# A change to a kernel

A Trainium2 kernel in raw Bass. Each change is traced through the code before it is run; then its result is given, and at the end why.

## The inputs

From the reference program:

~~~python
D_MODEL = 1024
BATCH = 1
SEQ = 512
DEPTH = 2
DEC_BATCH = 8
DEC_SEQ = 16
PAST_LEN = 512
CHUNK = 64
QBLOCK = 128
N_A = DEPTH // 2
N_B = DEPTH - N_A
H_A = 4
DK_A = D_MODEL // 2 // H_A
DV_A = D_MODEL // H_A
KD_A = H_A * DK_A
VD_A = H_A * DV_A
GATE_RANK = 16
GATE_TAU = 16.0
IN_A = 2 * KD_A + 2 * VD_A + GATE_RANK
H_B = 8
NOPE = 128
ROPE = 64
V_B = D_MODEL // H_B
VD_B = H_B * V_B
Q_LORA = 384
KV_LORA = 256
IN_B = Q_LORA + VD_B
ROPE_BASE = 10000.0
EPS = 1e-6
kernel_name = "yoco_gla_mla_streaming_step"
_drawn_inputs = setup_inputs
def setup_inputs(seed: int = 0) -> dict:
    key = jax.random.key(seed)
    ks = jax.random.split(key, 24)
    f32 = jnp.float32
    def w(k, shape, fan_in):
        return jax.random.normal(k, shape, f32) * (fan_in ** -0.5)
    def g(k, shape):
        return 1.0 + 0.05 * jax.random.normal(k, shape, f32)
    return {
        "x_prompt": jax.random.normal(ks[0], (BATCH, SEQ, D_MODEL), f32),
        "x_sample": jax.random.normal(ks[1], (DEC_BATCH, DEC_SEQ, D_MODEL), f32),
        "state_gla": jax.random.normal(ks[2], (N_A, DEC_BATCH, H_A, DK_A, DV_A), f32),
        "cache_ckv": jax.random.normal(ks[3], (DEC_BATCH, PAST_LEN, KV_LORA), f32),
        "cache_krope": jax.random.normal(ks[4], (DEC_BATCH, PAST_LEN, ROPE), f32),
        "a_norm_pre": g(ks[5], (N_A, D_MODEL)),
        "a_w_in": w(ks[6], (N_A, D_MODEL, IN_A), D_MODEL),
        "a_w_gate2": w(ks[7], (N_A, GATE_RANK, KD_A), GATE_RANK),
        "a_b_gate": 0.1 * jax.random.normal(ks[8], (N_A, KD_A), f32),
        "a_head_norm": g(ks[9], (N_A, VD_A)),
        "a_w_out": w(ks[10], (N_A, VD_A, D_MODEL), VD_A),
        "a_norm_post": g(ks[11], (N_A, D_MODEL)),
        "kv_norm": g(ks[12], (D_MODEL,)),
        "kv_w_down": w(ks[13], (D_MODEL, KV_LORA + ROPE), D_MODEL),
        "kv_latent_norm": g(ks[14], (KV_LORA,)),
        "kv_w_uk": w(ks[15], (KV_LORA, H_B * NOPE), KV_LORA),
        "kv_w_uv": w(ks[16], (KV_LORA, VD_B), KV_LORA),
        "b_norm_pre": g(ks[17], (N_B, D_MODEL)),
        "b_w_in": w(ks[18], (N_B, D_MODEL, IN_B), D_MODEL),
        "b_q_norm": g(ks[19], (N_B, Q_LORA)),
        "b_w_uq": w(ks[20], (N_B, Q_LORA, H_B * (NOPE + ROPE)), Q_LORA),
        "b_w_out": w(ks[21], (N_B, VD_B, D_MODEL), VD_B),
        "b_norm_post": g(ks[22], (N_B, D_MODEL)),
    }
def setup_inputs(seed=0):
    import zlib
    import numpy as np
    out = dict(_drawn_inputs(seed))
    spreads = {}
    factors = {}
    for name, (base, spread) in spreads.items():
        noise = np.random.default_rng([zlib.crc32(name.encode()), seed]).standard_normal(out[name].shape)
        drawn = base * np.exp(spread * noise) if base else spread * noise
        out[name] = __import__('jax').numpy.asarray(drawn.astype(out[name].dtype))
    for name, factor in factors.items():
        out[name] = (out[name] * factor).astype(out[name].dtype)
    return out
~~~

## The kernel

This version passes the check below. Parts that the changes do not touch are left out, as marked.

~~~python
import concourse.bass as bass
from concourse import mybir
from contextlib import ExitStack
P = 128
D = 1024
KD = D // P
SEQ = 512
SB, SL = 8, 16
PAST = 512
NP = SEQ // P
NT = NP + 1
TOK = NT * P
HALF = TOK // 2
HA, DK, DV = 4, 128, 256
RANK = 16
HB, NOPE, ROPE, VB = 8, 128, 64, 128
RH = ROPE // 2
QL, KL = 384, 256
KQ, KC = QL // P, KL // P
EPS = 1e-6
NEG = -float(2 ** 120)
SCALE = (NOPE + ROPE) ** -0.5
PIECE = 1024
NSTAGE = 4
NBANK = 4
VG = DV + RANK
EARLY_GATE = 2
def columns(sizes):
    out, at = {}, 0
    for name, n in sizes:
        out[name] = (at, at + n)
        at += n
    return out, at
CONST, NCONST = columns((("ident", P), ("mask_p", P), ("mask_s", P), ("parity", 2), ("cos", NT * RH), ("sin", NT * RH)))
CONST_R, NCONST_R = columns((("cum_p", P + 2), ("cum_s", P + 2), ("early", P), ("late", P), ("ones", P), ("others", 2 * P)))
def slabs():
    def halves(w, base, gain):
        return [[(w, k, k + 4, base, 256, gain)] for k in (0, 4)]
    def nope(h):
        return ("b_w_uq", 0, KQ, h * (NOPE + ROPE), NOPE, "b_q_norm"), ("kv_w_uk", 0, KC, h * NOPE, NOPE, None)
    def head(h):
        return *nope(h), ("w_ukT", h, h + 1, 0, KL, None)
    out = {"v0g": [[("v0g", 2 * j, 2 * j + 2, 0, VG, None)] for j in range(KD // 2)]}
    for h in range(HA):
        qk = [[("a_w_in", 0, KD, h * DK, DK, None)], [("a_w_in", 0, KD, (HA + h) * DK, DK, None)]]
        v, g = (halves("a_w_in", base + h * DV, None) for base in (2 * HA * DK, 2 * HA * DK + HA * DV))
        for name, x in ((("g", h), g), (("qk", h), qk)) if h == 0 else ((("qk", h), qk), (("v", h), v), (("g", h), g)):
            out[name] = x
    for s in range(4):
# ... lines 50 to 66 left out
SLABS = slabs()
SLAB_NO = {name: n for n, name in enumerate(SLABS)}
SLAB_AT = {name: n % 2 for name, n in SLAB_NO.items()}
HALF_AT = {name: 0 for name in SLABS}
SLAB_AT["v0g"] = 3
PITCH = {name: 2 * VG if name == "v0g" else PIECE for name in SLABS}
# ... lines 73 to 78 left out
def halves_of(name):
    return {(SLAB_AT[name], HALF_AT[name] + i) for i in range(1 if name[0] in ("uvn", "hd") else 2)}
def slabs_before():
    held, out = {}, {}
    for name in SLABS:
        out[name] = list(dict.fromkeys(held[at] for at in sorted(halves_of(name)) if at in held))
        held.update((at, name) for at in halves_of(name))
    return out
BEFORE = slabs_before()
def steps():
    out = []
    def load(name):
        out.extend(("piece", name, j) for j in range(len(SLABS[name])))
    for k in range(KD):
        out += [("xk", k)]
        if k % 2 == 0:
            out += [("piece", "v0g", k // 2)]
        out += [("xq", k), ("vx", k)]
        if k == KD - 2:
            out += [("gw",)]
    out += [("rq",), ("gf",), ("gfl",)]
    out += [("vg", i) for i in range(3)]
    load(("g", 0))
    out += [("g0", 0), ("glT",), ("const",), ("g0", 1)]
    for t in range(NT):
        out += [("z", t)]
    load(("qk", 0))
    out += [("ln",), ("g0", 2), ("lg", 0), ("lg", 1), ("lgh", 0), ("qp", 0), ("lg", 2), ("lgh", 1), ("lg", 3), ("lgh", 2), ("kp", 0), ("c", 0),
            ("lg", 4), ("lgh", 3), ("c", 1), ("lgh", 4), ("c", 2), ("c", 3), ("c", 4)]
    out += [("lds", 0), ("g0", 3)]
    for h in range(HA):
        last = h + 1 == HA
        if h:
            out += [("e", h), ("qp", h), ("q", h)]
        else:
            out += [("em",), ("k", h)]
        if h:
            out += [("k", h), ("qlo", h), ("klo", h)]
            load(("g", h))
            out += [("v", h)]
        out += [("kT", h)]
        if h:
            out += [("vs", h)]
        else:
            out += [("e", h), ("q", h), ("qlo", h), ("klo", h)]
        out += [("sc", h)]
        if not h:
            load(("qk", h + 1))
            out += [("sclo", h), ("U", h), ("g0", 4), ("Slo", h), ("stp", h)]
        else:
            out += [("sclo", h), ("U", h), ("Slo", h), ("stp", h)]
            load(("wo", "A", 0) if last else ("qk", h + 1))
            out += [("gl", t) for t in range(EARLY_GATE)] if last else [("gt", h), ("gts", h)]
        out += [("os", h), ("Us", h, 0), ("Us", h, 1), ("sts", h)]
        if last:
            out += [("o", h), ("ldr",)]
            for t in range(EARLY_GATE, NT):
                out += [("gl", t), ("oT", t - EARLY_GATE)]
            out += [("oT", t) for t in range(NT - EARLY_GATE, NT)]
            load(("wo", "A", 1))
        else:
            load(("v", h + 1))
            out += [("o", h), ("lds", h + 1)]
    project_out(out, load, "A")
    latent_layer(out, load)
    project_out(out, load, "B")
    return out
# ... lines 146 to 196 left out
def prompt_heads(out, load):
    for h in range(-1, HB):
# ... lines 199 to 212 left out
        elif h == 4:
            out += [("piece", ("wo", "B", 0), 0)]
        elif h == 5:
            out += [("ct", 0), ("cr", 0)]
        elif h == 6:
            out += [("ct", 1), ("cr", 1), ("ss", 0), ("cs", 0)]
def samples(out, load):
    for b in range(SB):
# ... lines 221 to 229 left out
        if b == 4:
            out += [("piece", ("wo", "B", 0), 1)]
        if b in (5, 6):
            out += [("y0", b - 5), ("piece", "uv", b - 5)]
        if b == SB - 1:
            load(("wo", "B", 1))
# ... lines 236 to 238 left out
PARTS = {
    "const": ("sp", "act"), "piece": ("sp", "pool", "act", "dve"), "lds": ("sp",), "sts": ("sp",), "stp": ("sp",), "ldr": ("sp",),
    "och": ("sp",), "y0": ("pe", "act", "dve"), "oy": ("sp",), "keep": ("sp",), "ldk": ("sp",), "yt": ("pe", "act"), "xk": ("act", "dve"), "xq": ("act", "pool"), "vx": ("pe",), "rq": ("pe", "dve", "pool"), "gw": ("act", "dve"),
    "gf": ("dve", "act"), "gfl": ("dve",), "vg": ("act", "dve"), "glT": ("pe", "act"), "g0": ("pe", "act", "dve"), "kp": ("pe", "act"), "em": ("act",), "xT": ("pe", "act", "dve"),
    "z": ("pe", "dve", "act"), "ln": ("act",), "lg": ("dve",), "lgh": ("act", "dve"), "qp": ("pe",), "rs": ("act",), "c": ("pe", "act"), "e": ("act",),
    "q": ("dve", "act"), "k": ("pe", "dve", "act"), "qlo": ("dve",), "klo": ("dve",),
    "v": ("pe", "act", "dve"), "vs": ("pe", "act", "dve"), "kT": ("pe", "act", "dve"), "sc": ("pe", "dve", "act"),
    "sclo": ("dve",), "gt": ("pe", "act", "dve"), "gts": ("pe", "act", "dve"), "U": ("pe", "dve", "act"),
    "Slo": ("dve",), "os": ("pe", "act", "pool", "dve"), "o": ("pe", "act", "pool", "dve"), "Us": ("pe", "dve"),
    "oT": ("pe", "act", "dve"), "y": ("pe", "act", "dve"), "ys": ("pe", "act", "dve"), "r": ("pool", "dve"),
    "rx": ("pool", "dve"), "lc": ("pe", "act", "dve"), "lcn": ("pool", "dve"), "gl": ("pe", "act", "dve"),
    "cn": ("act", "dve"), "cT": ("pe", "act", "dve"), "qa": ("pe", "act", "dve"), "qas": ("pe", "act", "dve"),
    "kq": ("pe", "act", "dve"), "kqs": ("pe", "act", "dve"), "qs": ("pool", "dve"), "gb": ("pe", "act", "dve"),
    "qT": ("pe", "act", "dve"), "qr": ("pe", "dve"), "qrT": ("pe", "act", "dve"), "qn": ("pe", "act", "dve"),
    "N": ("dve",), "Oh": ("act", "dve"), "cx": ("pe", "act", "dve"), "soh": ("act", "dve"), "kh": ("pe", "act", "dve"), "vh": ("pe", "act", "dve"), "qabs": ("pe", "act", "dve"),
    "S": ("pe", "dve", "act"), "T": ("pe", "act", "dve"), "O": ("pe", "dve"), "ct": ("sp", "act", "dve"),
    "cr": ("sp", "act", "pool"), "ss": ("pe", "dve", "act"), "cs": ("sp", "act", "pool"),
    "st": ("pe", "act", "dve"), "sv": ("pe", "dve"), "so": ("pe", "dve"),
}
def parts(step):
    if step == ("xq", 0):
        return ("act",)
    if step == ("qp", 0):
        return ("pe", "act")
    if step == ("k", 0):
        return ("dve", "act")
    if step[0] == "piece" and not any(w[5] for w in SLABS[step[1]][step[2]]):
        return ("sp", "act", "dve")
    return PARTS[step[0]]
LAST_READER = {k: [e for e in p if e in ("act", "dve")][-1] for k, p in PARTS.items() if "pe" in p and len(p) > 1}
LAST_READER.update({k: "dve" for k in ("k", "sc", "U")})
LAST_READER["S"] = LAST_READER["ss"] = "act"
LAST_READER["z"] = LAST_READER["vg"] = "dve"
STEPS = steps()
assert len(set(STEPS)) == len(STEPS)
STAGED = [s for s in STEPS if s[0] in ("piece", "ct", "cr", "cs")]
STAGED_NO = {s: n for n, s in enumerate(STAGED)}
assert [s[1:] for s in STAGED if s[0] == "piece"] == [(name, j) for name, pieces in SLABS.items() for j in range(len(pieces))]
def stage_counts():
    count, out = [0] * NSTAGE, []
    for n, step in enumerate(STAGED):
        windows = SLABS[step[1]][step[2]] if step[0] == "piece" else [("cache", 0, 1)]
        for w, k0, k1, *_ in windows:
            count[n % NSTAGE] += 16 * (k1 - k0 if w == "uq_rope" else 1)
        out.append(count[n % NSTAGE])
    return out
STAGE_COUNT = stage_counts()
def count_parts():
    at = {e: {} for e in ("pe", "act", "dve", "pool")}
    for s in STEPS:
        for e in at.keys() & set(parts(s)):
            at[e][s] = len(at[e]) + 1
    return at
AT = count_parts()
def read_out(step):
    if step in (("qp", 0), ("kp", 0)):
        return "act", *step
    if step[0] in ("yt", "qp"):
        return "dve", {"yt": "r", "qp": "q"}[step[0]], *step[1:]
    return LAST_READER[step[0]], *step
BANKED = [("vg", i) for i in range(3)] + [s for s in STEPS if "pe" in PARTS[s[0]] and s[0] not in ("vx", "rq") and s != ("k", 0)]
BANK_NO = {s: n for n, s in enumerate(BANKED)}
USERS = {"v0g": ("vx", KD - 1), "kvc": ("lc", NT - 1), "ql0": ("qas",), "kq": ("kqs",), "uqr": ("qr", NT - 1), "uv": ("so",)}
for _h in range(HA):
    USERS["qk", _h] = ("k", _h) if _h else ("kp", 0)
    if _h:
        USERS["v", _h] = ("vs", _h)
    USERS["g", _h] = ("g0", NT - 1) if not _h else ("gts", _h) if _h + 1 < HA else ("gl", NT - 1)
for _ph in "AB":
    for _s in range(4):
        USERS["wo", _ph, _s] = ("ys", _ph, _s) if _s < 3 else ("yt", _ph, NT - 1)
for _s in range(4):
    USERS["gb", _s] = ("gb", _s, 1)
for _h in range(HB):
# ... lines 313 to 315 left out
STAT = {}
# ... lines 317 to 321 left out
NSTAT = max(b for _, b in STAT.values())
UNITS = ((3, 0), (2, 1))
KEY_UNITS = ((0, 3), (1, 2))
def program(nc, dram, outs):
    fp32, fp32r = mybir.dt.float32, mybir.dt.float32r
    ALU, ACT, AX = mybir.AluOpType, mybir.ActivationFunctionType, mybir.AxisListType
    MUL, ADD, SUB = ALU.mult, ALU.add, ALU.subtract
    (y_prompt, y_sample, st_prompt, st_sample, ckv_prompt, krope_prompt, ckv_sample, krope_sample) = outs
    kept = nc.dram_tensor("kept_rows", (P, NT, D), fp32, kind="Internal").ap()
# ... lines 331 to 338 left out
    with ctx:
        def sem(name):
            return ctx.enter_context(nc.semaphore(name))
        place = [-(-nc.sbuf_base // 64) * 64]
        def sb(name, shape, dt=fp32):
            size = 2 if dt == mybir.dt.bfloat16 else 4
            for n in shape[1:]:
                size *= n
            at = place[0]
            place[0] += -(-size // 32) * 32
            assert place[0] <= nc.sbuf_usable_end, (name, place[0], nc.sbuf_usable_end)
            return nc.alloc_sbuf_tensor_at(name, shape, dt, offset=at)
        def pair(name, shape):
            return sb(name + "_hi", shape, fp32r), sb(name + "_lo", shape, fp32r)
        def raw(ap):
            return ap.bitcast(fp32)
        def over(ap, n):
            return ap.unsqueeze(2).to_broadcast([ap.shape[0], ap.shape[1], n])
        def times(ap, n):
            return ap.unsqueeze(1).to_broadcast([ap.shape[0], n, ap.shape[1]])
        stage = [sb(f"stage{i}", [P, PIECE]) for i in range(NSTAGE)]
        slab_at = [place[0] + 8 * PIECE * i for i in range(4)]
        slab = {i: pair(f"slab{i}", [P, 2 * PIECE]) for i in range(2)}
        const = sb("const", [P, NCONST])
        const_r = sb("const_r", [P, NCONST_R], fp32r)
        gain = {n: sb("gain_" + n, [P, k]) for n, k in
# ... lines 365 to 372 left out
        rows_at = place[0]
        rows = sb("rows", [P, NT, D])
        gate_at = place[0]
        gate3 = sb("gate3", [P, HA * DK], fp32r)
# ... lines 377 to 438 left out
        thb = sb("thb", [P, TOK])
        flat_rows = rows[:, :, :].rearrange("p t d -> p (t d)")
        qln = flat_rows[:, 0:NT * QL].rearrange("p (t n) -> p t n", n=QL)
        gateT = flat_rows.rearrange("p (h n) -> p h n", n=TOK)
# ... lines 443 to 472 left out
        def put(at, name, shape, dt=fp32):
            place[0] = at
            return sb(name, shape, dt)
# ... lines 476 to 486 left out
        assert place[0] <= block_at[3]
        place[0] = block_at[4]
        slab[2] = pair("slab2", [P, 2 * PIECE])
        assert place[0] <= phase_at
        pb = [ctx.enter_context(nc.psum_tensor(f"bank{i}", [P, 2, 512], fp32)) for i in range(NBANK)]
        flat = [b[:, :, :].rearrange("p a n -> p (a n)") for b in pb]
        def cst(name, p=P):
            a, b = CONST[name]
            return const[0:p, a:b]
        def cst_r(name, p=P):
            a, b = CONST_R[name]
            return const_r[0:p, a:b]
        ident = cst("ident")
        def rotary_to(t, p):
            return qS[p, :, t * P:(t + 1) * P] if t < NP else qS_s[p, :, :, :].rearrange("p b h n -> p h b n")
        def rotary_from(row, t):
            v = row[0:ROPE, :].rearrange("p (h n) -> p h n", n=P)
            return v if t < NP else v.rearrange("p h (b n) -> p h b n", n=SL)
        def first_raw(kind):
            return rows[:, 4 if kind == "qp" else 3, D - TOK:D]
        def first_gate(t):
            return th0[:, t, :] if t < 3 else th1[:, :] if t < 4 else Em[:, 0:DV]
        def late_gate(t):
            return Em[:, t * DV:(t + 1) * DV] if t < EARLY_GATE else th[:, (t - EARLY_GATE) * DV:(t - EARLY_GATE + 1) * DV]
        def latent_to(i, t):
            return cT[i][:, :, t * P:(t + 1) * P] if t < NP else cT_s[i][:, :, :]
        def values_to(g, i, t):
            return vN[:, 4:HB, i, t, :] if g == 0 else vN[:, 0:4, i, t, :]
        def by_stream(x, h):
            return x.rearrange("p k b (h n) -> p k b h n", n=SL)[:, :, :, h, :]
        def S1(name, src=None, t=None):
            a, b = STAT[name]
            src = stat if src is None else src
            return src[:, a:b] if t is None else src[:, a + t:a + t + 1]
        done = {"pe": sem("tensor_done"), "act": sem("scalar_done"), "dve": sem("vector_done"), "pool": sem("gpsimd_done")}
        act_own, dve_own, pool_own = sem("scalar_own"), sem("vector_own"), sem("gpsimd_own")
        consts_in, const_r_in, x_in, gains_in = sem("consts_in"), sem("const_r_in"), [sem(f"x{k}_in") for k in range(KD)], sem("gains_in")
        first_gain_in = sem("first_gain_in")
# ... lines 525 to 528 left out
        def after(eng, who, *step):
            eng.wait_ge(done[who], AT[who][step])
        def before_bank(eng, step):
            n = BANK_NO[step]
            if n >= NBANK:
                after(eng, *read_out(BANKED[n - NBANK]))
            return pb[n % NBANK], flat[n % NBANK]
        def banks(step):
            n = BANK_NO[step] % NBANK
            return pb[n], flat[n]
        def weights(name):
            at = HALF_AT[name] * PIECE
            return [x[:, at:] for x in slab[SLAB_AT[name]]]
        def value(h):
            return vN[:, (h + 4) % HB, :, :, :]
        def spot(n, i):
            _kind, name, j = STAGED[n]
            _w, k0, k1, _c0, cols, _g = SLABS[name][j][i]
            if name == "kq":
                wide = sum(w[4] for w in SLABS[name][j])
                at = sum(w[4] for w in SLABS[name][j][:i])
                return stage[n % NSTAGE][:, 0:(k1 - k0) * wide].rearrange("p (k n) -> p k n", n=wide)[:, :, at:at + cols]
            at = sum((w[2] - w[1]) * w[4] for w in SLABS[name][j][:i])
            return stage[n % NSTAGE][:, at:at + (k1 - k0) * cols].rearrange("p (k n) -> p k n", n=cols)
        def staged_as(kind, step):
            x = stage[STAGED_NO[step] % NSTAGE]
            if kind == "cr":
                return x[:, 0:PAST]
            return x[:, :].rearrange("p (k n) -> p k n", n=PAST if kind == "ct" else KL)
        def used(name, j):
            return sum((w[2] - w[1]) * w[4] for w in SLABS[name][j])
        block = ctx.enter_context(nc.Block())
        @block.sync
        def _(sp):
            def load_stage(n):
                step = STAGED[n]
                if n >= NSTAGE:
                    old = STAGED[n - NSTAGE]
                    after(sp, parts(old)[-1], *old)
                if step[0] != "piece":
                    b, m = step[1], PAST if step[0] == "cr" else KC * PAST
                    source = {"ct": "ckvT", "cr": "kropeT", "cs": "cache_ckv"}[step[0]]
# ... lines 571 to 588 left out
            def load_x(k):
                sp.dma_start(x_raw[:, k, :], dram["xT"][:, k, :]).then_inc(x_in[k], 16)
# ... lines 591 to 593 left out
            for k in range(1, KD):
                load_x(k)
                if k % 2 == 0:
                    load_stage(k // 2)
            sp.dma_start(const[:, :], dram["const"]).then_inc(consts_in, 16)
            sp.dma_start(gate_raw[:, :], dram["gate3"]).then_inc(gate_in, 16)
            for n, g in gain.items():
                if n != "a_norm_pre":
                    sp.dma_start(g[:, :], dram[n]).then_inc(gains_in, 16)
            for step in STEPS:
# ... lines 604 to 606 left out
                if step in STAGED_NO:
                    n = STAGED_NO[step] + NSTAGE
                    if n < len(STAGED):
                        load_stage(n)
                elif kind == "const":
                    sp.dma_start(const_raw[:, :], dram["const_r"]).then_inc(const_r_in, 16)
                elif kind == "lds":
# ... lines 614 to 622 left out
                elif kind == "sts":
                    h = step[1]
                    after(sp, "dve", "Us", h, 1)
                    sp.dma_start(st_sample[0, :, h].rearrange("b k v -> k b v"), st_s[:, :, :]).then_inc(state_out, 16)
                elif kind == "stp":
                    h = step[1]
                    after(sp, "dve", "U", h)
# ... lines 630 to 664 left out
            def link(ins):
                own[0] += 1
                ins.then_inc(pool_own, 1)
                pool.wait_ge(pool_own, own[0])
            def rms(name, width, count, factor=1.0):
                s, r = S1(name), S1(name, stat2)
                link(pool.tensor_scalar(r, s, 1.0 / width, EPS, MUL, ADD))
                if factor == 1.0:
                    return pool.tensor_tensor(r, r, minus_half[:, 0:count], ALU.pow)
                link(pool.tensor_tensor(r, r, minus_half[:, 0:count], ALU.pow))
                return pool.tensor_scalar(r, r, factor, None, MUL)
# ... lines 676 to 747 left out
        def _(act):
            def copy(out, in_):
                return act.activation(out, in_, ACT.Copy)
            act.wait_ge(first_gain_in, 16)
            for step in STEPS:
# ... lines 753 to 758 left out
                bank, row = banks(step) if step in BANK_NO else (None, None)
                if kind == "const":
                    act.wait_ge(const_r_in, 16)
                    last = copy(const_r[:, :], const_raw[:, :])
                elif kind == "piece":
                    _, name, j = step
                    n = STAGED_NO[step]
# ... lines 766 to 779 left out
                elif kind == "gw":
                    act.wait_ge(gate_in, 16)
                    last = copy(gate3[:, :], gate_raw[:, :])
                elif kind == "gf":
                    act.wait_ge(ones_set, 2)
                    last = copy(gl3[:, :, :].rearrange("p t (g n) -> p t g n", n=32)[:, :, 0:2, 0:RANK],
                                glf[:, :, :].unsqueeze(2).to_broadcast([P, NT, 2, RANK]))
                elif kind == "glT":
                    last = copy(glT3[:, :], row[:, 0:TOK])
                elif kind == "vg":
                    act.wait_ge(done["pool"], AT["pool"][("rq",)])
                    for t in range(2 * step[1], min(2 * step[1] + 2, NT)):
                        last = act.activation(vv[0][:, t, :], bank[:, t % 2, 0:DV], ACT.Copy, scale=S1(("rr",), stat2, t))
                elif kind == "g0":
                    t = step[1]
                    if t > 3:
# ... lines 796 to 807 left out
                    v = bank[:, :, 0:2 * (P + 2)].rearrange("p a (h n) -> p a h n", n=P + 2)
                    copy(cumT[:, :, t * P:(t + 1) * P].rearrange("p (a h) n -> p a h n", a=2), v[:, :, :, 0:P])
                    last = copy(decay[:, :, t:t + 1].rearrange("p (a h) n -> p a h n", a=2), v[:, :, :, P:P + 1])
                elif kind == "e":
                    h = step[1]
                    if h:
                        after(act, "dve", "k", h - 1)
                        after(act, "dve", "Us", h - 1, 1)
                    if h == 1:
                        after(act, "dve", "g0", 4)
                    act.activation(Ep[:, :], cumT[:, h, :], ACT.Exp)
                    if h:
                        act.activation(Em[:, :], cumT[:, h, :], ACT.Exp, scale=-1.0)
                    last = act.activation(eB[:, :], decay[:, h, :], ACT.Exp)
                elif kind == "em":
                    after(act, "dve", "g0", 2)
                    last = act.activation(Em[:, :], cumT[:, 0, :], ACT.Exp, scale=-1.0)
                elif kind in ("qp", "kp"):
                    last = copy(first_raw(kind).rearrange("p (a n) -> p a n", a=2), bank[:, :, 0:HALF])
                elif kind == "q":
                    last = copy(qT[0][:, :], tmp[:, :])
                elif kind == "k":
                    last = copy(kT[0][:, :], kt[:, :])
                elif kind == "sc":
                    last = copy(scT[0][:, :], tmp[:, :])
                elif kind == "v":
                    for t in range(NP):
                        last = act.activation(vv[0][:, t, :], row[:, t * DV:(t + 1) * DV], ACT.Copy, scale=S1(("rr",), stat2, t))
                elif kind == "gl":
                    t = step[1]
                    if t < EARLY_GATE:
                        after(act, "dve", "k", HA - 1)
                    else:
                        after(act, "dve", "Slo", HA - 1)
                        act.wait_ge(final_out, 16 * HA)
                    last = act.activation(late_gate(t), bank[:, 0, 0:DV], ACT.Tanh, scale=S1(("rh",), stat2, t))
                elif kind == "vs":
# ... lines 845 to 847 left out
                elif kind == "gt":
                    h = step[1]
                    if h:
                        after(act, "dve", "Slo", h)
                        act.wait_ge(final_out, 16 * (h + 1))
                    for t in range(NP):
# ... lines 854 to 900 left out
                elif kind == "gb":
                    _, s, j = step
                    after(act, "dve", *(("gb", s, 0) if j else ("gb", s + 1, 1) if s < 3 else ("kqs",)))
                    last = act.activation(thb[:, :].rearrange("p (a n) -> p a n", a=2), bank[:, :, 0:HALF], ACT.Tanh, scale=0.5)
                elif kind == "qrT":
                    t = step[1]
# ... lines 907 to 909 left out
                elif kind == "qn":
                    last = copy(qN[0][:, :].rearrange("p (a n) -> p a n", a=2), bank[:, :, 0:HALF])
                elif kind == "kh":
                    last = copy(kN[0][:, :], bank[:, 0, :])
# ... lines 914 to 969 left out
        def _(dve):
            own = [0]
            def link(ins):
                own[0] += 1
                ins.then_inc(dve_own, 1)
                dve.wait_ge(dve_own, own[0])
            def tt(out, a, b, op):
                return dve.tensor_tensor(out, a, b, op)
            def low(lo, full, hi):
                return dve.tensor_tensor(lo, full, raw(hi), SUB)
            def split_parity():
                for own, v in zip(v_own, vv):
                    ins = tt(own[:, :, :], times(raw(v[:, NP, :]), 2), over(cst("parity"), DV), MUL)
                return ins
            def rotate(out, src, tables, scratch):
                cos, sin = tables
                m = src.shape[1]
                t1, t2 = (scratch[:, i * m * RH:(i + 1) * m * RH].rearrange("p (m n) -> p m n", n=RH) for i in range(2))
                a, b = src[:, :, 0:RH], src[:, :, RH:ROPE]
                tt(t1, a, cos, MUL)
                link(tt(t2, b, sin, MUL))
                link(tt(out[:, :, 0:RH], t1, t2, SUB))
                tt(t1, b, cos, MUL)
                link(tt(t2, a, sin, MUL))
                return tt(out[:, :, RH:ROPE], t1, t2, ADD)
            dve.wait_ge(first_gain_in, 16)
            for step in STEPS:
# ... lines 997 to 1001 left out
                bank, row = banks(step) if step in BANK_NO else (None, None)
                if kind == "piece":
                    _, name, j = step
                    m = used(name, j)
# ... lines 1006 to 1008 left out
                elif kind == "xk":
                    k = step[1]
                    last = dve.scalar_tensor_tensor(hat[1][:, k, :], x_raw[:, k, :], gain["a_norm_pre"][:, k:k + 1], raw(hat[0][:, k, :]), MUL, SUB)
                elif kind == "rq":
                    last = dve.tensor_scalar(S1(("r",), stat2), banks(("vg", 2))[0][:, 1, 0:NT], 1.0 / D, EPS, MUL, ADD)
                elif kind == "gw":
                    last = low(gate3[32:64, :], gate_raw[32:64, :], gate3[32:64, :])
                elif kind == "gf":
                    dve.wait_ge(done["pool"], AT["pool"][("rq",)])
                    after(dve, "pe", "vx", KD - 1)
                    for i in range(3):
                        m = min(2, NT - 2 * i)
                        last = tt(glf[:, 2 * i:2 * i + m, :], banks(("vg", i))[0][:, 0:m, DV:VG], over(S1(("r",), stat2)[:, 2 * i:2 * i + m], RANK), MUL)
                elif kind == "gfl":
                    dve.wait_ge(done["act"], AT["act"][("gf",)])
                    last = low(gl3[:, :, 64:64 + RANK], glf[:, :, :], gl3[:, :, 0:RANK])
                elif kind == "vg":
                    for t in range(2 * step[1], min(2 * step[1] + 2, NT)):
                        last = dve.scalar_tensor_tensor(vv[1][:, t, :], bank[:, t % 2, 0:DV], S1(("rr",), stat2, t), raw(vv[0][:, t, :]), MUL, SUB)
                    if step[1] == 2:
                        dve.wait_ge(consts_in, 16)
                        link(last)
                        last = split_parity()
                elif kind == "g0":
                    t = step[1]
                    last = dve.scalar_tensor_tensor(rows[:, t, 0:DV], first_gate(t), 1.0, bank[:, 0, 0:DV], ADD, MUL)
                elif kind in ("xT", "oT"):
                    t = step[-1]
                    c = slice(t * P, (t + 1) * P)
                    last = low(hat[1][:, :, c], row.rearrange("p (k n) -> p k n", n=P), hat[0][:, :, c])
                elif kind == "z":
                    v = z_min[:, step[1], :]
                    link(dve.tensor_scalar(v, bank[:, 0, :], 0.0, None, ALU.min))
                    last = dve.scalar_tensor_tensor(z_abs[:, step[1], :], v, 2.0, bank[:, 0, :], MUL, SUB)
                elif kind == "lg":
                    after(dve, "act", "ln")
                    t = step[1]
                    last = tt(z_min[:, t, :], z_min[:, t, :], z_abs[:, t, :], SUB)
                elif kind == "lgh":
                    t = step[1]
                    last = low(lg[1][:, t, :], z_min[:, t, :], lg[0][:, t, :])
                elif kind == "q":
                    h = step[1]
                    after(dve, "act", "e", h)
                    if h == 0:
                        after(dve, "act", "const")
                        dve.wait_ge(own_set, 1)
                    if h:
                        after(dve, "pe", "qp", h)
                        v = banks(("qp", h))[0][:, :, 0:HALF]
                    else:
                        after(dve, "act", "qp", 0)
                        v = first_raw("qp").rearrange("p (a n) -> p a n", a=2)
                    link(dve.scalar_tensor_tensor(tmp[:, :].rearrange("p (a n) -> p a n", a=2), v, DK ** -0.5,
                                                  Ep[:, :].rearrange("p (a n) -> p a n", a=2), MUL, MUL))
                    mine = q_own[:, :, :].rearrange("p (g e) n -> p g e n", e=2)
                    q_s = tmp[:, SEQ:TOK].rearrange("p (g e n) -> p g e n", e=2, n=SL)
                    for e in range(2):
                        last = dve.tensor_copy(mine[:, :, e, e * SL:(e + 1) * SL], q_s[:, :, e, :])
                elif kind == "k":
                    if step[1] == 0:
                        after(dve, "act", "em")
                        after(dve, "act", "kp", 0)
                    v = bank[:, :, 0:HALF] if step[1] else first_raw("kp").rearrange("p (a n) -> p a n", a=2)
                    last = tt(kt[:, :].rearrange("p (a n) -> p a n", a=2), v, Em[:, :].rearrange("p (a n) -> p a n", a=2), MUL)
                elif kind == "qlo":
                    after(dve, "act", "q", step[1])
                    last = low(qT[1][:, :], tmp[:, :], qT[0][:, :])
                elif kind == "klo":
                    after(dve, "act", "k", step[1])
                    last = low(kT[1][:, :], kt[:, :], kT[0][:, :])
                elif kind == "sc":
                    tt(tmp[:, 0:SEQ].rearrange("p (t n) -> p t n", n=P), bank[:, 0, :].rearrange("p (t n) -> p t n", n=P),
                       times(cst("mask_p"), NP), MUL)
                    last = tt(tmp[:, SEQ:TOK], bank[:, 1, 0:P], cst("mask_s"), MUL)
                elif kind == "sclo":
                    after(dve, "act", "sc", step[1])
                    last = low(scT[1][:, :], tmp[:, :], scT[0][:, :])
                elif kind == "v":
                    for t in range(NP):
                        last = dve.scalar_tensor_tensor(vv[1][:, t, :], row[:, t * DV:(t + 1) * DV], S1(("rr",), stat2, t), raw(vv[0][:, t, :]), MUL, SUB)
                elif kind == "gl":
                    t = step[1]
                    v = late_gate(t)
                    o = rows[:, t, (HA - 1) * DV:HA * DV]
                    if t < EARLY_GATE:
                        last = dve.scalar_tensor_tensor(o, v, 1.0, bank[:, 0, 0:DV], ADD, MUL)
# ... lines 1096 to 1103 left out
                elif kind == "gt":
                    h = step[1]
                    last = dve.scalar_tensor_tensor(rows[:, 0:NP, h * DV:(h + 1) * DV], th.rearrange("p (t n) -> p t n", n=DV), 1.0,
                                                    row.rearrange("p (t n) -> p t n", n=DV), ADD, MUL)
                elif kind == "gts":
                    h = step[1]
                    last = dve.scalar_tensor_tensor(rows[:, NP, h * DV:(h + 1) * DV], Em[:, 0:DV], 1.0, bank[:, 0, 0:DV], ADD, MUL)
                elif kind == "U":
                    if step[1]:
                        dve.wait_ge(final_out, 16 * step[1])
                    for t in range(NP):
# ... lines 1115 to 1122 left out
                        else:
                            last = dve.tensor_scalar(st_in[:, 0, :], u, e_end, None, MUL)
                elif kind == "Slo":
                    after(dve, "act", "U", step[1])
                    last = low(st[1][:, 1:, :], st_in[:, 1:, :], st[0][:, 1:, :])
# ... lines 1128 to 1135 left out
                elif kind in ("o", "os"):
                    h = step[1]
                    for i, t in enumerate(range(NP) if kind == "o" else [NP]):
                        v = rows[:, t, h * DV:(h + 1) * DV]
                        o = row[:, i * DV:(i + 1) * DV]
                        last = (dve.scalar_tensor_tensor(v, o, S1(("o", h), stat2, t), v, MUL, MUL) if h + 1 < HA or t < EARLY_GATE
# ... lines 1142 to 1146 left out
                elif kind in ("y", "ys"):
                    _, ph, s = step
                    t = slice(0, NP) if kind == "y" else slice(NP, NT)
                    m = NP if kind == "y" else 1
                    y = rows if ph == "A" else y_rows
                    dve.wait_ge(post_in, 32 if ph == "A" else 48)
                    last = tt(y[:, t, s * 256:(s + 1) * 256], row[:, 0:m * 256].rearrange("p (t n) -> p t n", n=256),
                              times(post[:, s * 256:(s + 1) * 256], m), MUL)
                elif kind == "r":
                    _, ph, t = step
                    dve.wait_ge(rest_in, 32 if ph == "A" else 48)
                    r = S1(("yr", ph, t), stat2)
                    y, x = (rows, x1) if ph == "A" else (y_rows, xB)
                    yb, _row = banks(("yt", ph, t))
                    link(dve.scalar_tensor_tensor(y[:, t, 768:D], yb[:, 0, 0:256], r, post[:, 768:D], MUL, MUL))
                    dve.scalar_tensor_tensor(x[:, t, 0:768], y[:, t, 0:768], r, x[:, t, 0:768], MUL, ADD)
                    last = tt(x[:, t, 768:D], y[:, t, 768:D], x[:, t, 768:D], ADD)
                elif kind == "rx":
                    t = step[1]
                    last = dve.tensor_scalar(rows[:, t, :], x1[:, t, :], S1(("x1", t), stat2), None, MUL)
                elif kind == "lc":
                    if step[1] == 0:
# ... lines 1169 to 1272 left out
        def _(pe):
            def mm3(out, a, b, first, last):
                pe.matmul(out, a[0], b[0], start=first, stop=False)
                pe.matmul(out, a[0], b[1], start=False, stop=False)
                return pe.matmul(out, a[1], b[0], start=False, stop=last)
            def cut(pair_, *idx):
                return tuple(x[idx] for x in pair_)
            A_ = slice(None)
            def natural(row, name, tiles, cols, kts, src):
                w = [x[:, :].rearrange("p (j m) -> p j m", m=PIECE)[:, :, 0:4 * cols].rearrange("p j (k n) -> p j k n", n=cols) for x in weights(name)]
                for i, t in enumerate(tiles):
                    if name[0] == "wo" and name[1] == "A":
                        after(pe, "dve", "oT", t)
                    for k in range(kts):
                        if not src and (t, k) == (NP, 0):
                            after(pe, "dve", "soh")
                        last = mm3(row[:, i * 256:i * 256 + cols], cut(src, A_, k, slice(t * P, (t + 1) * P)) if src else outT(k, t),
                                   cut(w, A_, k // 4, k % 4), k == 0, k == kts - 1)
                return last
            def outT(k, t):
                return qS[:, k, t * P:(t + 1) * P] if t < NP else oS_s[:, k, :], oT_lo[:, k, t * P:(t + 1) * P]
            def ready(name):
                after(pe, "dve", "piece", name, len(SLABS[name]) - 1)
            for step in STEPS:
                if "pe" not in parts(step):
# ... lines 1298 to 1300 left out
                if kind in ("xT", "oT"):
# ... lines 1302 to 1306 left out
                    for k in range(KD):
                        last = pe.transpose(row[:, k * P:(k + 1) * P], rows[:, t, k * P:(k + 1) * P], ident)
                elif kind == "vx":
                    k = step[1]
                    after(pe, "dve", "xk", k)
                    after(pe, "dve", "piece", "v0g", k // 2)
                    w = [x[:, k * VG:(k + 1) * VG] for x in weights("v0g")]
                    for t in range(NT):
                        last = mm3(banks(("vg", t // 2))[0][:, t % 2, 0:VG], cut(hat, A_, k, slice(t * P, (t + 1) * P)), w, k == 0, k == KD - 1)
                elif kind == "rq":
                    after(pe, "pool", "xq", KD - 1)
                    for t in range(NT):
                        last = pe.matmul(banks(("vg", 2))[0][:, 1, t:t + 1], xsq[:, 0, t * P:(t + 1) * P], ones1[:, 0:1], start=True, stop=True)
                elif kind == "glT":
                    pe.wait_ge(done["dve"], AT["dve"][("gfl",)])
                    pe.wait_ge(consts_in, 16)
                    for t in range(NT):
                        last = pe.transpose(row[:, t * P:(t + 1) * P], raw(gl3[:, t, :]), ident)
                elif kind == "z":
                    t = step[1]
                    pe.wait_ge(done["act"], AT["act"][("glT",)])
                    pe.wait_ge(done["dve"], AT["dve"][("gw",)])
                    last = pe.matmul(bank[:, 0, :], glT3[:, t * P:(t + 1) * P], gate3[:, :], start=True, stop=True)
                elif kind == "g0":
                    ready(("g", 0))
                    last = natural(row, ("g", 0), [step[1]], DV, KD, hat)
                elif kind == "c":
                    t = step[1]
                    after(pe, "dve", "lgh", t)
                    after(pe, "act", "const")
                    m = cst_r("cum_p" if t < NP else "cum_s")
                    for h in range(HA):
                        o = bank[:, h // 2, (h % 2) * (P + 2):(h % 2 + 1) * (P + 2)]
                        pe.matmul(o, lg[0][:, t, h * DK:(h + 1) * DK], m, start=True, stop=False)
                        last = pe.matmul(o, lg[1][:, t, h * DK:(h + 1) * DK], m, start=False, stop=True)
                elif kind in ("qp", "k", "kp"):
                    h = step[1]
                    after(pe, "dve", "piece", ("qk", h), 0 if kind == "qp" else 1)
                    off = 0 if kind == "qp" else PIECE
                    w = [x[:, off:off + KD * DK].rearrange("p (k n) -> p k n", n=DK) for x in weights(("qk", h))]
                    for a in range(2):
                        for k in range(KD):
                            last = mm3(bank[:, a, 0:HALF], cut(w, A_, k), cut(hat, A_, k, slice(a * HALF, (a + 1) * HALF)), k == 0, k == KD - 1)
                elif kind == "gl":
                    ready(("g", HA - 1))
                    last = natural(row, ("g", HA - 1), [step[1]], DV, KD, hat)
                elif kind in ("v", "vs", "gt", "gts"):
                    name = ("v" if kind[0] == "v" else "g", step[1])
                    ready(name)
                    last = natural(row, name, [NP] if kind[-1] == "s" else range(NP), DV, KD, hat)
                elif kind == "kT":
                    after(pe, "dve", "k", step[1])
                    for t in range(NT):
                        last = pe.transpose(row[:, t * P:(t + 1) * P], kt[:, t * P:(t + 1) * P], ident)
                elif kind == "sc":
                    h = step[1]
                    after(pe, "dve", "klo", h)
                    for t in range(NT):
                        c = slice(t * P, (t + 1) * P)
                        last = mm3(row[:, c], cut(kT, A_, c), cut(qT, A_, c), True, True)
                elif kind == "U":
                    after(pe, "dve", *(("v", step[1]) if step[1] else ("vg", 2)))
                    after(pe, "dve", "kT", step[1])
                    for t in range(NP):
                        last = mm3(row[:, t * DV:(t + 1) * DV], cut(kn, A_, t), cut(vv, A_, t), True, True)
                elif kind == "Us":
                    _, h, j = step
                    after(pe, "dve", *(("vs", h) if h else ("vg", 2)))
                    after(pe, "dve", "kT", h)
                    for n, (x, y) in enumerate(((0, 0), (0, 1), (1, 0))):
                        for g in range(2):
                            own = slice((2 * j + g) * 2 * SL, (2 * j + g + 1) * 2 * SL)
                            last = pe.matmul(bank[:, g, :], kn[x][own, NP, :], v_own[y][own, :, :].rearrange("p e n -> p (e n)"), start=n == 0, stop=n == 2)
                elif kind == "o":
                    h = step[1]
                    after(pe, "dve", "sclo", h)
                    after(pe, "dve", "Slo", h)
                    for t in range(NP):
                        c = slice(t * P, (t + 1) * P)
# ... lines 1386 to 1389 left out
                elif kind == "os":
                    h = step[1]
                    pe.wait_ge(state_in, 16 * (h + 1))
                    for e in range(2):
                        for g in range(SB // 2):
                            b = 2 * g + e
                            pe.matmul(row[g * 2 * SL:(g + 1) * 2 * SL, 0:DV], q_own[:, b, :], st_s[:, b, :], start=e == 0, stop=False)
                    after(pe, "dve", "sclo", h)
                    after(pe, "dve", *(("vs", h) if h else ("vg", 2)))
                    last = mm3(row[:, 0:DV], cut(scT, A_, slice(SEQ, TOK)), cut(vv, A_, NP), False, True)
                elif kind in ("y", "ys"):
# ... lines 1401 to 1433 left out
                elif kind == "gb":
# ... lines 1435 to 1437 left out
                    for a in range(2):
                        for k in range(KD):
                            last = mm3(bank[:, a, 0:HALF], cut(w, A_, k, slice(j * P, (j + 1) * P)), cut(hat, A_, k, slice(a * HALF, (a + 1) * HALF)), k == 0, k == KD - 1)
                elif kind == "qr":
                    t = step[1]
# ... lines 1443 to 1453 left out
                elif kind == "qn":
# ... lines 1455 to 1457 left out
                    for a in range(2):
                        for k in range(KQ):
                            last = mm3(bank[:, a, 0:HALF], cut(w, A_, k), cut(qlT, A_, k, slice(a * HALF, (a + 1) * HALF)), k == 0, k == KQ - 1)
                elif kind == "kh":
                    h = step[1]
# ... lines 1463 to 1545 left out
_INS = ["x_prompt", "x_sample", "state_gla", "cache_ckv", "cache_krope", "a_norm_pre", "a_w_in", "a_w_gate2", "a_b_gate",
        "a_head_norm", "a_w_out", "a_norm_post", "kv_norm", "kv_w_down", "kv_latent_norm", "kv_w_uk", "kv_w_uv",
        "b_norm_pre", "b_w_in", "b_q_norm", "b_w_uq", "b_w_out", "b_norm_post"]
_GAINS = ["a_norm_pre", "a_head_norm", "kv_norm", "b_norm_pre", "b_q_norm"]
_OUTS = [(1, SEQ, D), (SB, SL, D), (1, 1, HA, DK, DV), (1, SB, HA, DK, DV), (1, SEQ, KL), (1, SEQ, ROPE), (SB, SL, KL), (SB, SL, ROPE)]
# ... lines 1551 to 1553 left out
    before = (i[:, None] <= i[None, :]).astype(np.float32)
# ... lines 1555 to 1568 left out
    const = [np.eye(P), before, before * same, (i[:, None] // SL % 2 == np.arange(2)[None, :]), np.cos(ang), np.sin(ang)]
    const_r = [cum_p, cum_s, row * (1 - half.T * 0 - (i >= P // 2)[None, :]), row * np.where(i >= P // 2, NEG, 0.0)[None, :], row * np.ones((1, P)), row * others[None, :]]
    return [np.ascontiguousarray(np.concatenate(x, axis=1).astype(np.float32)) for x in (const, const_r)]
def kernel(**inputs):
# ... lines 1573 to 1578 left out
    data = {name: _np.ascontiguousarray(inputs[name]) for name in _INS}
    data["const"], data["const_r"] = constants()
    for name in _GAINS:
        data[name] = _np.ascontiguousarray(data[name].reshape(-1, P).T)
# ... lines 1583 to 1594 left out
    data["kropeT"] = _np.ascontiguousarray(_np.tile(data["cache_krope"].transpose(0, 2, 1), (1, 2, 1)))
    data["w_ukT"] = _np.ascontiguousarray(data["kv_w_uk"].reshape(KL, HB, NOPE).transpose(2, 1, 0))
    for name, a in data.items():
        arrays[f"in_{name}_dram"] = a
        dram[name] = nc.dram_tensor(f"in_{name}_dram", a.shape, _mybir.dt.from_np(a.dtype), kind="ExternalInput").ap()
    outs = [nc.dram_tensor(f"out_{i}_dram", shape, _mybir.dt.float32, kind="ExternalOutput").ap() for i, shape in enumerate(_OUTS)]
# ... lines 1601 to 1604 left out
~~~

## The check

Each version is built for the chip and then run in the instruction-level simulator with its race detector on. The run must end, and the outputs must be finite and agree with the reference within bounds. A version can fail by a data race, a semaphore race, a deadlock, NaN or inf, wrong values, a read of memory that it has not written, or a refusal by the build. The simulator fills memory that was never written with NaN and refuses most reads of bytes that still belong to an earlier tile.

## Change 1, to the kernel above

~~~diff
--- before.py
+++ after.py
@@ -96,19 +96,19 @@
         out += [("xq", k), ("vx", k)]
         if k == KD - 2:
             out += [("gw",)]
-    out += [("rq",), ("gf",), ("gfl",)]
-    out += [("vg", i) for i in range(3)]
     load(("g", 0))
-    out += [("g0", 0), ("glT",), ("const",), ("g0", 1)]
+    out += [("rq",), ("vg", 0), ("gf",), ("gfl",), ("vg", 1), ("vg", 2), ("g0", 0), ("glT",), ("const",), ("piece", ("qk", 0), 0), ("g0", 1)]
     for t in range(NT):
         out += [("z", t)]
-    load(("qk", 0))
+    out += [("piece", ("qk", 0), 1)]
     out += [("ln",), ("g0", 2), ("lg", 0), ("lg", 1), ("lgh", 0), ("qp", 0), ("lg", 2), ("lgh", 1), ("lg", 3), ("lgh", 2), ("kp", 0), ("c", 0),
             ("lg", 4), ("lgh", 3), ("c", 1), ("lgh", 4), ("c", 2), ("c", 3), ("c", 4)]
     out += [("lds", 0), ("g0", 3)]
     for h in range(HA):
         last = h + 1 == HA
-        if h:
+        if h == 1:
+            out += [("e", h), ("q", h)]
+        elif h:
             out += [("e", h), ("qp", h), ("q", h)]
         else:
             out += [("em",), ("k", h)]
@@ -120,11 +120,11 @@
         if h:
             out += [("vs", h)]
         else:
-            out += [("e", h), ("q", h), ("qlo", h), ("klo", h)]
+            out += [("g0", 4), ("klo", h), ("e", h), ("q", h), ("qlo", h), ("U", h)]
         out += [("sc", h)]
         if not h:
             load(("qk", h + 1))
-            out += [("sclo", h), ("U", h), ("g0", 4), ("Slo", h), ("stp", h)]
+            out += [("Slo", h), ("stp", h), ("sclo", h), ("qp", h + 1)]
         else:
             out += [("sclo", h), ("U", h), ("Slo", h), ("stp", h)]
             load(("wo", "A", 0) if last else ("qk", h + 1))
@@ -258,7 +258,7 @@
 def parts(step):
     if step == ("xq", 0):
         return ("act",)
-    if step == ("qp", 0):
+    if step in (("qp", 0), ("qp", 1)):
         return ("pe", "act")
     if step == ("k", 0):
         return ("dve", "act")
@@ -291,7 +291,7 @@
     return at
 AT = count_parts()
 def read_out(step):
-    if step in (("qp", 0), ("kp", 0)):
+    if step in (("qp", 0), ("qp", 1), ("kp", 0)):
         return "act", *step
     if step[0] in ("yt", "qp"):
         return "dve", {"yt": "r", "qp": "q"}[step[0]], *step[1:]
@@ -502,8 +502,8 @@
         def rotary_from(row, t):
             v = row[0:ROPE, :].rearrange("p (h n) -> p h n", n=P)
             return v if t < NP else v.rearrange("p h (b n) -> p h b n", n=SL)
-        def first_raw(kind):
-            return rows[:, 4 if kind == "qp" else 3, D - TOK:D]
+        def first_raw(kind, h):
+            return rows[:, 4 - h if kind == "qp" else 2, D - TOK:D]
         def first_gate(t):
             return th0[:, t, :] if t < 3 else th1[:, :] if t < 4 else Em[:, 0:DV]
         def late_gate(t):
@@ -823,7 +823,7 @@
                     after(act, "dve", "g0", 2)
                     last = act.activation(Em[:, :], cumT[:, 0, :], ACT.Exp, scale=-1.0)
                 elif kind in ("qp", "kp"):
-                    last = copy(first_raw(kind).rearrange("p (a n) -> p a n", a=2), bank[:, :, 0:HALF])
+                    last = copy(first_raw(kind, step[1]).rearrange("p (a n) -> p a n", a=2), bank[:, :, 0:HALF])
                 elif kind == "q":
                     last = copy(qT[0][:, :], tmp[:, :])
                 elif kind == "k":
@@ -1053,12 +1053,12 @@
                     if h == 0:
                         after(dve, "act", "const")
                         dve.wait_ge(own_set, 1)
-                    if h:
+                    if h > 1:
                         after(dve, "pe", "qp", h)
                         v = banks(("qp", h))[0][:, :, 0:HALF]
                     else:
-                        after(dve, "act", "qp", 0)
-                        v = first_raw("qp").rearrange("p (a n) -> p a n", a=2)
+                        after(dve, "act", "qp", h)
+                        v = first_raw("qp", h).rearrange("p (a n) -> p a n", a=2)
                     link(dve.scalar_tensor_tensor(tmp[:, :].rearrange("p (a n) -> p a n", a=2), v, DK ** -0.5,
                                                   Ep[:, :].rearrange("p (a n) -> p a n", a=2), MUL, MUL))
                     mine = q_own[:, :, :].rearrange("p (g e) n -> p g e n", e=2)
@@ -1069,7 +1069,7 @@
                     if step[1] == 0:
                         after(dve, "act", "em")
                         after(dve, "act", "kp", 0)
-                    v = bank[:, :, 0:HALF] if step[1] else first_raw("kp").rearrange("p (a n) -> p a n", a=2)
+                    v = bank[:, :, 0:HALF] if step[1] else first_raw("kp", 0).rearrange("p (a n) -> p a n", a=2)
                     last = tt(kt[:, :].rearrange("p (a n) -> p a n", a=2), v, Em[:, :].rearrange("p (a n) -> p a n", a=2), MUL)
                 elif kind == "qlo":
                     after(dve, "act", "q", step[1])
~~~

### Trace

1. The hunks, in order.
 - Step list, start: the `g0` pieces move ahead of `rq`; `vg 0` moves ahead of `gf`; `qk 0` piece 0 goes before `g0 1` and piece 1 after the `z` steps.
 - Step list, head 1: `qp 1` is removed from before `q 1`.
 - Step list, head 0: the order becomes `kT 0, g0 4, klo 0, e 0, q 0, qlo 0, U 0, sc 0`, then the pieces of `qk 1`, then `Slo 0, stp 0, sclo 0, qp 1`.
 - `parts` and `read_out`: `qp 1` runs on pe and act, and its bank is released by act.
 - `first_raw(kind, h)`: qp 0 uses row 4, qp 1 row 3 and kp row 2 (formerly row 3), columns 384 to 1023.
 - act `qp`/`kp`, dve `q` and dve `k`: they use the new addresses, and dve `q` for h = 1 waits on act.

2. Start-up order. Can `vg 0` before `gf` free bank 0 too early? `BANKED` begins vg 0, 1, 2 (banks 0, 1, 2), then g0 0 = 3, glT = 4, g0 1 = 5. glT reuses bank 0 and its bank wait is for dve `vg 0`, which now precedes the read `banks(("vg", i))[0][:, 0:m, DV:VG]` in `gf`. The glT body also has `pe.wait_ge(done["dve"], AT["dve"][("gfl",)])`, and gfl follows gf on dve, so the read is covered. g0 1 takes bank 1 and waits for dve `vg 1`, which comes after gf. Act `vg 0` waits on pool `rq`, which nothing moved behind it.

3. The sp queue at `const`. Piece n = 5 (`g0`, 1) used to follow the dve `vg` steps, so the DMA into `const_raw` inherited that order through dve; now it inherits the `xk` steps and the two `g0` pieces, not the `vg` steps. Whether `const_raw` shares bytes with anything that pool `xq` or a `vg` step uses is in the omitted allocations, so this stays open and carries no weight.

4. Banks from there on: z 0..4 = 6..10, g0 2 = 11, qp 0 = 12, kp 0 = 13, c 0..4 = 14..18, g0 3 = 19, kT 0 = 20, g0 4 = 21, U 0 = 22, sc 0 = 23, qp 1 = 24, os 0 = 25, Us = 26 and 27, o 0 = 28, k 1 = 29. Hence g0 4 is in bank 1 (after act c 3), U 0 in bank 2 (after act c 4), sc 0 in bank 3 (after dve g0 3) and qp 1 in bank 0 (after dve kT 0). o 0 reuses bank 0 after act `qp 1`, which exists because `parts` now names act. Bank reuse is consistent.

5. The raw rows. qp 1 goes to `rows[:, 3, 384:1024]`, while `g0` writes columns 0 to 255 only, so the two are disjoint. `gt 1` later writes columns 256 to 511 of rows 0 to 3, but on dve, after dve `q 1` has read the row and been linked. kp moves to row 2 and `k 0` reads that same address after `after(dve, "act", "kp", 0)`. Rows 2 and 3 do not meet, so qp 1 cannot overwrite kp. Other tensors laid over `rows` are not printed.

6. Is there a cycle around qp 1? On pe it needs dve `piece ("qk",1) 0`. `qk 1` sits in slab 1 (number 3), held before by `g0` (number 1), whose last user is `g0 4`, now earlier on pe. Dve reaches the piece after sc 0, which needs only pe sc 0. Act reaches qp 1 after those pieces. `q 1` waits for act qp 1, which precedes it in act's order. No cycle appears in the printed lines; act's extra wait inside `g0` for t > 3 is not printed.

7. Now `klo` and `qlo` in head 0. The pe code of `sc` is untouched:
 `after(pe, "dve", "klo", h)` then `mm3(row[:, c], cut(kT, A_, c), cut(qT, A_, c), True, True)`.
 It reads kT hi and lo, and qT hi and lo. Before the change dve ran `q 0, qlo 0, klo 0`, so the count of klo implied qlo, and qlo implied act's `q 0` through `after(dve, "act", "q", step[1])`. For h of 1 or more the list still has `qlo, klo`, so the one wait still covers both.

8. For h = 0 the dve order is now k 0, kT 0, g0 4, klo 0, q 0, qlo 0, U 0, sc 0. If klo 0 has count N in `AT["dve"]`, q 0 is N+1 and qlo 0 is N+2. Pe sc 0 waits for N. When N is reached, dve has not even begun q 0, which itself waits for act `e 0`; act then writes `copy(qT[0][:, :], tmp[:, :])` and dve writes `low(qT[1][:, :], tmp[:, :], qT[0][:, :])`. Neither write is implied by N.

9. Does another pe wait cover those writes? Pe's steps since klo's place are g0 4, U 0 and sc 0.
 - g0 4: `ready(("g", 0))`, a dve piece long past, and bank 1 after act c 3.
 - U 0: dve `vg 2` and dve `kT 0`, both before klo, and bank 2 after act c 4.
 - sc 0: dve klo 0, and bank 3 after dve g0 3.
 None refers to act `q 0` or dve `qlo 0`. The common prologue of the pe loop (three omitted lines) has to hold the skip, the kind and the bank; nothing printed suggests a per-step wait on qlo there. Act's and dve's `U 0` come after qlo, but pe issues U 0 without waiting for either. The overview page of the Trainium skill states that engines run in parallel and synchronize only through semaphores, so pe's read of both qT tensors is unordered with their two writers.

10. Could the timing hide it? Pe has the g0 4 and U 0 matmuls to run, while act needs tanh, two exponentials and a copy, and dve needs q, two small copies and qlo. Even if the writes finish first, no increment that pe waited for orders them, so a detector working from semaphores would see it. If they are late, qT holds old or unwritten bytes.

11. Remaining readers. `os 0` reads `q_own`, written in dve `q 0`; pe has by then waited in qp 1 for dve piece `("qk",1) 0`, which lies after q 0 and qlo 0. That one is ordered. `sclo 0` waits for act `sc 0`; `o 0` waits for dve sclo and Slo, whose swap is harmless since both are waited for. For `tmp`, dve sc 0 overwrites it after qlo 0, which waited for act q 0, so act's read of tmp is finished. `e 1` waits for dve k 0, Us 0 1 and g0 4, all earlier on dve.

12. Weighing: one fault rests on printed lines and holds on every schedule: pe `sc 0` reads qT behind a wait for klo 0, which no longer follows qlo 0. Unwritten contents or wrong scores would be a consequence of the same missing order; an overlap at const_raw is only a possibility. The forecast is a data race on `qT[0]` and `qT[1]` between pe and act or dve.

Verdict before the run: it fails with a data race (chance of passing: 4 in 100).

### Result

The version read memory that it had not written, or went out of bounds.

~~~text
RuntimeError: Attempt to read data for sbuf tensor qT_hi_85 (id: 42) accessed memory that's potentially conflicting with
  - z_abs_105 (line 350, 
~~~

## Trying a fix

Steps 7 to 9 found it: the refused read of `qT_hi_85` (id 42) is pe `sc 0` reading `qT[0]` while its bytes still belong to `z_abs_105`. The message is cut after line 350. Pe must also wait for dve `qlo`, which keeps the new order intact.

~~~diff
--- before.py
+++ after.py
@@ -1362,4 +1362,5 @@
                     h = step[1]
                     after(pe, "dve", "klo", h)
+                    after(pe, "dve", "qlo", h)
                     for t in range(NT):
                         c = slice(t * P, (t + 1) * P)
~~~

Dve `qlo 0` follows act `q 0`, so the added wait puts both qT writes before `sc 0`; the klo wait keeps kT ordered in every head. No cycle arises, because act and dve reach `q 0` and `qlo 0` after only `g0 4` and earlier pe steps. No count or space changes. The remaining risk is a second fault in left-out overlays of `rows`, slab 0 or `const_raw`, which the early stop could have hidden. Chance of passing: 77 in 100.

The patched version passed the check.

The run confirms that ordering `sc 0` behind `qlo 0` ends the refused read, and that no second fault that this check reports was hidden. The message names no engine, but the only added line is a wait on pe before `sc 0`, so the refused read came from pe behind that point. That the bytes meet those of `z_abs_105` is taken from the message; the lines that place the two buffers are left out. The patched version was not run on a chip. The patch cures the fault and gives up only a start before qT is written. Moving `klo 0` behind `qlo 0` in the step list would also mend it, against the new order.

## Why change 1 failed

The deciding rule is the one in the Trainium skill's architecture overview: engines run in parallel and synchronize only through semaphores. Before the change, head 0 ran q, qlo, klo on dve, so the klo count alone implied both qT writes, the first through `after(dve, "act", "q", step[1])`. A chip would be exposed too, since pe could multiply old bytes into the scores; not run.

The trace in hindsight. Steps 7 to 9 reached the cause. Step 9 wrongly counts `g0 4` among pe's steps since klo's place: the list has it before `klo 0`, so only `U 0` and `sc 0` come after. Step 10 likewise sets the `g0 4` matmuls against act's tanh, but that tanh reads their result and `klo 0` stands behind dve `g0 4`, so those matmuls could not have hidden the fault. Step 12 was right that unwritten contents would be a consequence of the same missing order, but "The forecast is a data race" picked the wrong report. The check as printed also "refuses most reads of bytes that still belong to an earlier tile", and the first writers of qT in the printed lines are `q 0` and `qlo 0`, the steps pe no longer waited for. That pointed to a memory-read failure whenever pe arrives early. Step 10 listed both timings, including "old or unwritten bytes", but did not choose, though the act and dve chain of `e 0` and `q 0` stands before the writes.

The overlay itself is not printed, but first use alone was visible. Step 3's open question about `const_raw` is no fault the check reports: the patched version keeps that order and passes.

To carry over. When two producer steps on one engine are reordered, recheck each consumer that waits only on the formerly last one; if the skipped write is the buffer's first, a reader that comes early may be stopped for reading unwritten memory, or another tensor's bytes where the buffer overlays one, rather than by a race report.
